# A change to a kernel

A Trainium2 kernel in Tile. Each change is traced through the code before it is run; then its result is given, and at the end why.

## The inputs

From the reference program:

~~~python
D_MODEL = 1024
BATCH = 1
SEQ = 512
DEPTH = 2
N_MIXERS = 3
BLOCK = 128
ROPE_THETA = 500000.0
ROPE_FRAC = 4
EPS = 1e-6
NEG_INF = -1e30
A_HEADS = 8
A_QK_DIM = 128
A_ROPE_DIM = A_QK_DIM // ROPE_FRAC
A_NOPE_DIM = A_QK_DIM - A_ROPE_DIM
A_V_DIM = 128
A_KV_RANK = 256
IDX_HEADS = 16
IDX_DIM = 64
TOPK_MAX = 256
B_HEADS = 16
B_KV_HEADS = 4
B_HEAD_DIM = 64
B_WINDOW = 128
C_HEADS = 8
C_HEAD_DIM = 128
C_BRANCHES = ((128, 1), (512, 4), (2048, 16))
MEM_LEN = 256
MEM_HEADS = 4
MEM_HEAD_DIM = 64
MEM_WIDTH = MEM_HEADS * MEM_HEAD_DIM
D_FF = 2816
CONV_WIDTH = 3
MIX_WIDTH = 1024
OUT_IN = MIX_WIDTH + MEM_WIDTH
A_SPLITS = (A_HEADS * A_QK_DIM, A_KV_RANK, A_ROPE_DIM, IDX_HEADS * IDX_DIM, IDX_DIM, IDX_HEADS, MEM_WIDTH)
B_SPLITS = (B_HEADS * B_HEAD_DIM, B_KV_HEADS * B_HEAD_DIM, B_KV_HEADS * B_HEAD_DIM, MEM_WIDTH)
C_SPLITS = (C_HEADS * C_HEAD_DIM, C_HEADS * C_HEAD_DIM, C_HEADS * C_HEAD_DIM, MEM_WIDTH)
N_A = len(range(0, DEPTH, N_MIXERS))
EXPAND = 2
def setup_inputs(seed=0):
    out = dict(first_inputs(seed))
    for name, value in second_inputs(seed + 1).items():
        if name != "x":
            out[name + "_2"] = value
    return out
def setup_inputs(seed=0):
    import zlib
    import numpy as np
    out = dict(_drawn_inputs(seed))
    spreads = {}
    factors = {'g_mem': 8.0,
     'a_kv_norm': 6.797,
     'b_sinks': 5.94,
     'f_conv_b': 2.875,
     'a_norm_2': 5.295,
     'kv_norm_2': 64.0,
     'cmp_pos_k_2': 58.858,
     'cmp_pos_v_2': 30.176,
     'b_norm_2': 64.0,
     'final_norm_2': 29.799,
     'g_ffn': 3.87}
    for name, (base, spread) in spreads.items():
        noise = np.random.default_rng([zlib.crc32(name.encode()), seed]).standard_normal(out[name].shape)
        drawn = base * np.exp(spread * noise) if base else spread * noise
        out[name] = __import__('jax').numpy.asarray(drawn.astype(out[name].dtype))
    for name, factor in factors.items():
        out[name] = (out[name] * factor).astype(out[name].dtype)
    return out
~~~

## The kernel

This version passes the check below. Parts that the changes do not touch are left out, as marked.

~~~python
from contextlib import ExitStack, contextmanager
import numpy as np
import concourse.bass as bass
import concourse.tile as tile
from concourse import mybir
from concourse._compat import with_exitstack
F32 = mybir.dt.float32
FR = mybir.dt.float32r
I32 = mybir.dt.int32
AF = mybir.ActivationFunctionType
ALU = mybir.AluOpType
AX = mybir.AxisListType
PSUM = bass.MemoryType.PSUM
S = 512
D = 1024
# ... lines 16 to 35 left out
WAIT = object()
LOADED = object()
class Queue:
# ... lines 39 to 43 left out
    def add(self, gen, name=None):
        self.tasks.append([gen, name, 0])
# ... lines 46 to 72 left out
    def fill(self, n):
        while n > 0 and self.tasks and self.step():
            n -= 1
    def until(self, name):
        n = 0
        while any(t[1] == name for t in self.tasks + self.sides):
            n = 0 if self.step() else n + 1
            assert n < 100
    def drain(self):
        n = 0
        while self.tasks or self.sides:
            n = 0 if self.step() else n + 1
            assert n < 100
def run(gen):
    for _ in gen:
        pass
# ... lines 89 to 103 left out
class Kern:
# ... lines 105 to 113 left out
        self.ps_mm = pool("ps_mm", 2, space=PSUM)
# ... lines 115 to 118 left out
        self.wlive, self.wmax = 0, 3
# ... lines 120 to 128 left out
    def more_pages(self, n):
        with self.tc.tile_pool(name="yp", bufs=n) as self.yp:
            self.yfree = n
            yield
    def ysplit(self, src):
        hl = []
        for _ in range(2):
            hl.append(self.yp.tile([128, S], FR, tag="y", name="y") if self.yfree else self.page(FR))
# ... lines 137 to 139 left out
    def page(self, dt=F32):
        return self.pgp.tile([128, S], dt, tag="pg", name="pg")
# ... lines 142 to 144 left out
    def mmt(self):
        return self.ps_mm.tile([128, S], F32, tag="mm", name="mm")
    def anyb(self):
        self.bn += 1
        return (self.mmt, self.tt, self.ot)[self.bn % 3]()
# ... lines 150 to 158 left out
    def split(self, src, hi, lo, he="A", le="V"):
        nc = self.nc
        if he == "A":
            nc.scalar.copy(out=hi, in_=src)
        else:
            nc.vector.tensor_copy(out=hi, in_=src)
        e = nc.vector if le == "V" else nc.gpsimd
        e.tensor_tensor(out=lo, in0=src, in1=hi.bitcast(F32), op=ALU.subtract)
    def mul(self, out, a, b, e="V"):
        (self.nc.vector if e == "V" else self.nc.gpsimd).tensor_tensor(out=out, in0=a, in1=b, op=ALU.mult)
    def add(self, out, a, b, e="V"):
        (self.nc.vector if e == "V" else self.nc.gpsimd).tensor_tensor(out=out, in0=a, in1=b, op=ALU.add)
    def mm(self, out, lhsT, rhs, start, stop):
        self.nc.tensor.matmul(out=out, lhsT=lhsT, rhs=rhs, start=start, stop=stop)
    def mm3(self, out, lh, ll, rh, rl, start, stop):
        self.mm(out, lh, rh, start, False)
        self.mm(out, lh, rl, False, False)
        self.mm(out, ll, rh, False, stop)
    def wload(self, dram, c0, cn):
        nc = self.nc
        raw = self.wrp.tile([128, 1024], F32, tag="wr", name="wr")
        nc.sync.dma_start(out=raw[:, 0:cn], in_=dram[:, c0:c0 + cn])
        hi = self.whp.tile([128, 1024], FR, tag="wh", name="wh")
        lo = self.wlp.tile([128, 1024], FR, tag="wl", name="wl")
        self.wn += 1
        dve = self.lo_dve and self.wn % self.lo_dve == 0
        self.split(raw[:, 0:cn], hi[:, 0:cn], lo[:, 0:cn], "A", "V" if dve else "P")
        return hi, lo
    def proj(self, *args, **kw):
        run(self.proj_g(*args, **kw))
    def proj_g(self, ps, dram, rhs, M=128, chunk=8, K=None, first=0):
        K = (K or len(rhs)) - first
        n = -(-K // chunk)
        per = -(-K // n)
        ws = []
        def load():
            c0 = per * len(ws)
            ws.append(self.wload(dram, (first + c0) * M, (min(K, c0 + per) - c0) * M))
            self.wlive += 1
        for k in range(K):
            if k // per == len(ws):
                load()
                if k == 0:
                    yield LOADED
            while first + k >= len(rhs):
                yield WAIT
            wh, wl = ws[k // per]
            rh, rl = rhs[first + k]
            sl = slice((k % per) * M, (k % per + 1) * M)
            self.mm3(ps, wh[:, sl], wl[:, sl], rh, rl, k == 0, k == K - 1)
            if k % per == 2 and len(ws) < n and self.wlive < self.wmax:
                load()
            if k % per == per - 1 or k == K - 1:
                self.wlive -= 1
            yield
    def setup(self):
# ... lines 215 to 219 left out
        nc.gpsimd.affine_select(out=self.ident, in_=self.ident, pattern=[[1, 128]], compare_op=ALU.is_equal,
                                fill=0.0, base=0, channel_multiplier=-1)
# ... lines 222 to 282 left out
    def sq_add(self, acc, src, g=None, last=False):
# ... lines 284 to 291 left out
    def ms_col(self, acc, nblk, scale, eps=EPS):
        nc = self.nc
        ps = self.st()
# ... lines 295 to 302 left out
    def rsqrt(self, ms):
        n = ms.shape[-1]
        rc = self.sm(n)
# ... lines 306 to 313 left out
        ps = self.st()
        self.mm(ps[:, 0:128 * n], self.ones, dg[:, 0:128 * n], True, True)
        rb = self.page()
        nc.scalar.copy(out=rb[:, 0:128 * n], in_=ps[:, 0:128 * n])
        return rb
    def stats(self, acc, nblk=4, scale=1.0 / D):
        rc = self.rsqrt(self.ms_col(acc, nblk, scale))
        return rc, self.bcast(rc)
    def stats_g(self, acc, n1, n2, nblk, scale, done):
        for _ in range(n1):
            yield WAIT
        rc = self.rsqrt(self.ms_col(acc, nblk, scale))
        for _ in range(n2):
            yield WAIT
        done(rc, self.bcast(rc))
    def norm_g(self, acc, r):
        yield from self.stats_g(acc, 0, 1, 4, 1.0 / D, lambda *a: r.extend(a))
    def opening(self, gens, stats, at=(10, 16)):
        n = 0
        for g in gens:
            for p in g:
                if p is LOADED:
                    continue
                n += 1
                if n in at:
                    next(stats, None)
        run(stats)
    def gsplit(self, x, gname, k):
        nc = self.nc
        g = self.col(gname, k) if isinstance(gname, str) else gname[:, k:k + 1]
        hi, lo = self.page(FR), self.page(FR)
        nc.scalar.activation(out=hi, in_=x, func=AF.Copy, scale=g)
        nc.vector.scalar_tensor_tensor(out=lo, in0=x, scalar=g, in1=hi.bitcast(F32), op0=ALU.mult, op1=ALU.subtract)
        return hi, lo
    def scaled(self, cs, rb, e="V"):
        r = []
        for t in cs:
            p = self.page()
            self.mul(p, t, rb, e)
            r.append(p)
        return r
    def rope(self, ps, cs, masks=(SWAP8,)):
        nc = self.nc
        C, Sn = cs
        sh = self.page()
        n = 128 // len(masks)
        for i, m in enumerate(masks):
            nc.vector.stream_shuffle(out=sh[i * n:(i + 1) * n], in_=ps[i * n:(i + 1) * n], mask=m)
        q = self.page()
        self.mul(q, ps, C)
        self.mul(sh, sh, Sn)
        self.add(q, q, sh)
        return q
    def stack2(self, q, le="V"):
        nc = self.nc
        s0, s1 = self.page(FR), self.page(FR)
# ... lines 370 to 372 left out
        e.tensor_tensor(out=s0[64:128], in0=q[0:64], in1=s0[0:64].bitcast(F32), op=ALU.subtract)
        e.tensor_tensor(out=s1[0:64], in0=q[64:128], in1=s1[64:128].bitcast(F32), op=ALU.subtract)
        return s0, s1
    def rep_split(self, k, r0, hi, lo, le="V"):
        nc = self.nc
        src = k[r0:r0 + 64]
        o = 64 - r0
        nc.scalar.copy(out=hi[r0:r0 + 64], in_=src)
        nc.scalar.copy(out=hi[o:o + 64], in_=src)
        for b in (r0, o):
            (nc.vector if le == "V" else nc.gpsimd).tensor_tensor(out=lo[b:b + 64], in0=src, in1=hi[r0:r0 + 64].bitcast(F32),
                                                                  op=ALU.subtract)
    def score64(self, ps, qs, blk, kh, kl):
        t = slice(128 * blk, 128 * blk + 128)
        self.mm(ps, qs[:, t], kh, True, False)
        self.mm(ps, qs[:, t], kl, False, True)
    def normalise(self, row, r4, segs, e):
        nc = self.nc
        for i, (o, n) in enumerate(segs):
            r = r4[:, i:i + 1]
            if e == "P":
                self.mul(row[:, o:o + n], row[:, o:o + n], r.to_broadcast([128, n]), "P")
            else:
                nc.vector.tensor_scalar(out=row[:, o:o + n], in0=row[:, o:o + n], scalar1=r, scalar2=None, op0=ALU.mult)
    def transpose_rows(self, row, banks):
        nc = self.nc
        th = self.pthp.tile([128, 1280], FR, tag="pth", name="pth")
        tl = self.ptlp.tile([128, 1280], FR, tag="ptl", name="ptl")
        at = 0
        for blocks in banks:
            ps = self.tt()
            for b, o in enumerate(blocks):
                nc.tensor.transpose(out=ps[:, 128 * b:128 * b + 128], in_=row[:, o:o + 128], identity=self.ident)
            n = 128 * len(blocks)
            self.split(ps[:, 0:n], th[:, at:at + n], tl[:, at:at + n])
# ... lines 408 to 412 left out
    def causal_head(self, score, masks, scale, values, gate=None):
# ... lines 414 to 432 left out
        def finish():
# ... lines 434 to 436 left out
            if gate is not None:
                self.mul(r4, r4, gate)
            self.normalise(row, r4, [(ROW_OFF[i], 128 * (i + 1)) for i in range(4)], "P")
# ... lines 440 to 442 left out
    def pv64(self, o, blocks, start, stop):
        n = len(blocks)
        for b, (v, ph, pl, c, w) in enumerate(blocks):
            self.mm(o[:, c:c + w], v, ph, start and b == 0, False)
            self.mm(o[:, c:c + w], v, pl, False, stop and b == n - 1)
    def causal_blocks(self, vs, th, tl):
        return [(vs[j], th[:, PT_OFF[j]:PT_OFF[j] + 512 - 128 * j], tl[:, PT_OFF[j]:PT_OFF[j] + 512 - 128 * j],
# ... lines 450 to 454 left out
    def fsplit(self, src, le="V"):
        hi, lo = self.page(FR), self.page(FR)
        self.split(src, hi, lo, "A", le)
        return hi, lo
    def mem_load(self):
        self.mem_raw = []
        for kk in range(4):
# ... lines 462 to 464 left out
            self.mem_raw.append(p)
    def mem_norm(self):
        nc = self.nc
        raw, acc = self.mem_raw, None
        for p in raw:
            acc = self.sq_add(acc, p)
        self.add(acc[:, 0:256], acc[:, 0:256], acc[:, 256:512])
        hl = []
        for kk in range(4):
            hi, lo = self.page(FR), self.page(FR)
            for a in range(2):
                sl = slice(256 * a, 256 * a + 256)
                g = self.col("g_mem", 2 * kk + a)
                nc.scalar.activation(out=hi[:, sl], in_=raw[kk][:, sl], func=AF.Copy, scale=g)
                nc.vector.scalar_tensor_tensor(out=lo[:, sl], in0=raw[kk][:, sl], scalar=g, in1=hi[:, sl].bitcast(F32),
                                               op0=ALU.mult, op1=ALU.subtract)
                hl.append((hi[:, sl], lo[:, sl]))
        self.mem_hl = hl
        def done(rc, rb):
            self.mem_rc, self.mem_rb = rc, rb
        yield from self.stats_g(acc, 4, 10, 2, 1.0 / D, done)
    def mem_kv(self, layer, done, each):
        nc = self.nc
        kh = [self.page(FR), self.page(FR)]
        kl = [self.page(FR), self.page(FR)]
        for t in range(2):
            ps = self.anyb()
            yield from self.proj_g(ps[:, 0:256], self.d["w_mem_k"][layer, t], self.mem_hl)
            km = self.page()
            self.mul(km[:, 0:256], ps[:, 0:256], self.mem_rb[:, 0:256])
            for a in range(2):
                sl = slice(256 * a, 256 * a + 256)
                self.rep_split(km[:, 0:256], 64 * a, kh[t][:, sl], kl[t][:, sl], "P")
            each()
        vs = [self.page(FR) for _ in range(2)]
        chunks = [self.wload(self.d["w_mem_v"][layer], 1024 * c, 1024) for c in range(2)]
        self.wlive += 2
        yield LOADED
        for b in range(2):
            ps = self.anyb()
            t = slice(128 * b, 128 * b + 128)
            for kk in range(8):
                wh, wl = chunks[kk // 4]
                xh, xl = self.mem_hl[kk]
                w = slice(256 * (kk % 4), 256 * (kk % 4) + 256)
                self.mm3(ps[:, 0:256], xh[:, t], xl[:, t], wh[:, w], wl[:, w], kk == 0, kk == 7)
                if kk == 7:
                    self.wlive -= 1
                yield
            v = vs[b].rearrange("p (h two d) -> p h two d", h=4, two=2)
            src = ps[:, 0:256].rearrange("p (h d) -> p h d", h=4)
            rc = self.mem_rc[:, b:b + 1]
            nc.scalar.activation(out=v[:, :, 0, :], in_=src, func=AF.Copy, scale=rc)
            nc.vector.scalar_tensor_tensor(out=v[:, :, 1, :], in0=src, scalar=rc, in1=v[:, :, 0, :].bitcast(F32),
                                           op0=ALU.mult, op1=ALU.subtract)
            each()
        done(kh, kl, vs)
    def mem_heads(self, qm, kv, out):
        nc = self.nc
        scale = 64 ** -0.5
        kh, kl, vs = kv
        ops = {}
        def head(h):
            t, a = divmod(h, 2)
            sl = slice(256 * a, 256 * a + 256)
            st = {}
            def scores():
# ... lines 532 to 534 left out
                for b in range(2):
                    ps = self.st()
                    for c in range(2):
                        self.score64(ps[:, 256 * c:256 * c + 256], qm[t][a], 2 * b + c, kh[t][:, sl], kl[t][:, sl])
# ... lines 539 to 546 left out
            def finish():
                r4 = self.sm(4)
                nc.vector.reciprocal(out=r4, in_=st["l4"])
                self.normalise(st["row"], r4, [(256 * i, 256) for i in range(4)], "P")
            def transpose():
                st["t"] = self.transpose_rows(st["row"], [[256 * i + 128 * j for i in range(4)] for j in range(2)])
            def values():
                th, tl = st["t"]
                o = self.ot()
                self.pv64(o, [(vs[j].rearrange("p (h d) -> p h d", h=4)[:, h, :], th[:, 512 * j:512 * j + 512],
# ... lines 557 to 560 left out
                if a == 1:
                    out.append(self.fsplit(ops[t]))
            return Head(scores, finish, transpose, values)
        return [head(h) for h in range(4)]
    def out_proj(self, queue, dram, rhs, K, x, gname=None, g2=None, cut=0):
        r = {"x": [], "hl": [], "acc": None, "acc2": None}
        part = {}
        def early(m):
            xm = x(m)
            ps = self.mmt()
            yield from self.proj_g(ps, dram[m], rhs, K=cut)
            part[m] = self.page()
            self.add(part[m], ps, xm)
        def task(m):
            xm = part[m] if cut else x(m)
            ps = self.mmt()
            yield from self.proj_g(ps, dram[m], rhs, K=K, first=cut)
            xn = self.page()
            self.add(xn, ps, xm)
            r["x"].append(xn)
            if gname is not None:
                r["hl"].append(self.gsplit(xn, gname, m))
            r["acc"] = self.sq_add(r["acc"], xn, last=m == 7)
# ... lines 584 to 591 left out
    def mixer_a(self, x, g, pos, put, out_g):
# ... lines 593 to 595 left out
        hl, accs = [], [None, None]
        def first_task(t, bank):
            ps = pst[t] = bank()
            yield from self.proj_g(ps, w[t], hl, K=8)
        banks = [self.mmt, self.tt, self.ot, self.tt, self.ot, self.mmt, self.tt, self.ot, self.mmt]
        queue = Queue(self)
# ... lines 602 to 606 left out
        for m in range(8):
            xm = xs[m]
            hl.append(self.gsplit(xm, g, m))
# ... lines 610 to 615 left out
            if m == 2:
                for _ in range(3):
# ... lines 618 to 620 left out
        run(angles)
        run(first[0])
        run(first[1])
        self.mem_load()
        tabs = self.rope_sin(tabs)
        put("rope", tabs)
        norm = []
        stats = self.stats_g(accs, 0, 1, 4, 1.0 / D, lambda *r: norm.extend(r))
        next(stats)
        run(first[2])
        run(stats)
        rc, rb = norm
        csk = self.scaled(tabs, rb)
        kt = self.rope(pst[8], csk, (SWAP8, SWAP16))
        cs16 = self.scaled_rows(tabs, rb, 0, 96, "V")
        qr[0] = self.rope(pst[0], cs16)
        cs32 = self.scaled_rows(tabs, rb, 96, 128, "P")
        run(first[3])
        for t in range(3, 8):
            queue.add(first_task(t, banks[t]), t)
        kih, kil = self.page(FR), self.page(FR)
        self.rep_split(kt, 0, kih, kil)
        krh, krl = self.page(FR), self.page(FR)
        self.split(kt[96:128], krh[96:128], krl[96:128])
# ... lines 645 to 650 left out
        accs = [None] + [self.page() for _ in range(3)]
# ... lines 652 to 665 left out
        def rotate(t):
            if t < 8:
                qr[t] = self.rope(pst[t], cs16)
# ... lines 669 to 672 left out
        def rounds(n):
            for _ in range(min(n, left[0])):
# ... lines 675 to 685 left out
        def c_task(t):
            ps = self.anyb()
            for n, p in enumerate(self.proj_g(ps, w[17 + t], hl)):
                if n == 4:
                    rounds(1)
                yield p
            c = self.page()
            self.mul(c, ps, rb)
            craw.append(c)
            cacc.append(self.sq_add(None, c))
# ... lines 696 to 698 left out
        def c_norm(rc, crb):
            for t in range(2):
                cn = self.page()
                nc.vector.scalar_tensor_tensor(out=cn, in0=craw[t], scalar=self.col("a_kv_norm", t), in1=crb, op0=ALU.mult, op1=ALU.mult)
                chl.append(self.fsplit(cn))
        qm, qa, kk, vh = [], {}, {}, {}
        def qm_task(t):
            ps = self.anyb()
            yield from self.proj_g(ps, w[19 + t], hl)
            rounds(1)
            q = self.page()
            self.mul(q, ps, rb)
            qm.append(self.stack2(q))
        def q_task(t):
            ps = self.anyb()
            yield from self.proj_g(ps, w[9 + t], hl)
            rounds(1)
            qa[t] = self.fsplit(self.rope(ps, cs32, (SWAP16,)), "P")
        def v_task(hg):
            wh, wl = self.wload(d["a_w_uv"], 1024 * hg, 1024)
            self.wlive += 1
            yield LOADED
            for b in range(4):
                ps = self.anyb()
                t = slice(128 * b, 128 * b + 128)
                for k in range(2):
                    c = slice(512 * k, 512 * k + 512)
                    self.mm3(ps, chl[k][0][:, t], chl[k][1][:, t], wh[:, c], wl[:, c], k == 0, k == 1)
                    yield
                vh[hg, b] = self.fsplit(ps)
            self.wlive -= 1
        def k_task(hg):
            ukh, ukl = self.wload(d["a_w_uk"], 768 * hg, 768)
            self.wlive += 1
            yield LOADED
            for hh in range(4):
                h = 4 * hg + hh
                ps = self.mmt()
                for k in range(2):
                    c = slice((2 * hh + k) * 96, (2 * hh + k) * 96 + 96)
                    self.mm3(ps[0:96], ukh[:, c], ukl[:, c], chl[k][0], chl[k][1], k == 0, k == 1)
                    yield
                kh, kl = self.page(FR), self.page(FR)
                self.split(ps[0:96], kh[0:96], kl[0:96])
                nc.sync.dma_start(out=kh[96:128].bitcast(F32), in_=krh[96:128].bitcast(F32))
                nc.sync.dma_start(out=kl[96:128].bitcast(F32), in_=krl[96:128].bitcast(F32))
                kk[h] = kh, kl
            self.wlive -= 1
# ... lines 747 to 750 left out
        queue.add(self.mem_kv(0, lambda *a: kvm.extend(a), lambda: rounds(1)), "kv")
# ... lines 752 to 756 left out
        queue.until(3)
# ... lines 758 to 760 left out
        for t in range(8):
            indexer(2 * t)
            rotate(t + 2)
            if t < 4:
                queue.until(t + 4)
            else:
                queue.fill(8)
            indexer(2 * t + 1)
            stack(t + 2)
        for i in range(1, 4):
            sl = accs[i][:, 128 * i:128 * i + 128]
            nc.gpsimd.affine_select(out=sl, in_=sl, pattern=[[-1, 128]], compare_op=ALU.is_ge, fill=FILL, base=0,
# ... lines 773 to 776 left out
        def head(h):
            hg, hh = divmod(h, 4)
            def score(sp, i, n):
                while h not in kk:
                    assert queue.step()
                t = slice(128 * i, 128 * i + 128)
                qh, ql = qa[h]
                kh, kl = kk[h]
                self.mm(sp, qh[:, t], kh[:, 0:n], True, False)
                self.mm(sp, qh[:, t], kl[:, 0:n], False, False)
                self.mm(sp, ql[:, t], kh[:, 0:n], False, True)
            def values(th, tl):
                o = self.ot()
                c = slice(128 * hh, 128 * hh + 128)
                for j in range(4):
                    q = slice(PT_OFF[j], PT_OFF[j] + 512 - 128 * j)
                    v = vh[hg, j]
                    self.mm3(o[:, 128 * j:512], v[0][:, c], v[1][:, c], th[:, q], tl[:, q], j == 0, j == 3)
                rhs.append(self.fsplit(o))
            return self.causal_head(score, masks, scale, values)
        queue.until("v")
# ... lines 798 to 800 left out
        res = self.out_proj(queue, d["a_w_out"], rhs, 10, x, out_g, cut=6)
        queue.fill(4)
        pipeline(self.mem_heads(qm, kvm, rhs) + [head(h) for h in range(8)], 3, queue, 5.3)
        queue.drain()
        return res
    def mixer_b(self, x, hl, stats, cs16, kv1, out_g):
# ... lines 807 to 809 left out
        kh, kl = [], []
        pss = [self.anyb() for _ in range(2)]
        norm = []
        self.opening([self.proj_g(pss[t], w[8 + t], hl) for t in range(2)], stats(norm), (8, 13))
        rc, rb = norm
        cs16 = self.scaled_rows(cs16, rb, 0, 96, "V")
        vs = []
        queue = Queue(self)
        qm, qb, rhs = [], {}, []
        def qm_task(t):
            ps = self.anyb()
            yield from self.proj_g(ps, w[10 + t], hl)
            q = self.page()
            self.mul(q, ps, rb)
            qm.append(self.stack2(q))
        def k_rope(t):
            k = self.rope(pss[t], cs16)
            for a in range(2):
                h, l = self.page(FR), self.page(FR)
                self.rep_split(k, 64 * a, h, l)
                kh.append(h)
                kl.append(l)
        def q_task(t):
            ps = self.anyb() if t < 2 else self.mmt()
            yield from self.proj_g(ps, w[t], hl)
            qb[t] = self.stack2(self.rope(ps, cs16), "P")
        ops = {}
        def head(h):
# ... lines 838 to 843 left out
            def scores():
# ... lines 845 to 849 left out
                for i in range(4):
# ... lines 851 to 853 left out
                    self.score64(sp[:, 0:n], qb[t][a], i, kh[g][:, k0:k0 + n], kl[g][:, k0:k0 + n])
# ... lines 855 to 863 left out
            def finish():
# ... lines 865 to 868 left out
                self.normalise(st["row"], r4, list(zip(off, width)), "P")
            def transpose():
                blk = lambda j, i: off[i] + (0 if i == 0 else 128 * (j - i + 1))
                st["t"] = self.transpose_rows(st["row"], [[blk(0, 0), blk(0, 1), blk(2, 2), blk(2, 3)],
                                                          [blk(1, 1), blk(1, 2), blk(3, 3)]])
            def values():
                th, tl = st["t"]
                o = self.ot()
                v = lambda j: vs[j].rearrange("p (g d) -> p g d", g=4)[:, g, :]
# ... lines 878 to 882 left out
                if a == 1:
                    rhs.append(self.fsplit(ops[t]))
# ... lines 885 to 888 left out
        queue.fill(8)
        k_rope(1)
        queue.add(self.nat_v(d["b_w_v"], hl, rc, 4, vs), "v")
        for t in range(8):
            queue.add(q_task(t), "q%d" % t)
        queue.until("v")
        queue.until("q0")
        queue.until("q1")
        res = self.out_proj(queue, d["b_w_out"], rhs, 10, x, out_g, cut=6)
        pipeline(self.mem_heads(qm, kv1, rhs) + [head(h) for h in range(16)], 3, queue, 5)
        queue.drain()
        return res
    def nat_v(self, dram, hl, rc, ng, outs):
        nc = self.nc
        N = 64 * ng
        per = 1024 // N
        chunks = [self.wload(dram, 1024 * c, 1024) for c in range(8 // per)]
        self.wlive += len(chunks)
        yield LOADED
        for b in range(4):
            ps = self.anyb()
            t = slice(128 * b, 128 * b + 128)
            for k in range(8):
                wh, wl = chunks[k // per]
                c = slice(N * (k % per), N * (k % per) + N)
                self.mm3(ps[:, 0:N], hl[k][0][:, t], hl[k][1][:, t], wh[:, c], wl[:, c], k == 0, k == 7)
                yield
            vp = self.page(FR)
            v = vp.rearrange("p (g two d) -> p g two d", g=ng, two=2)
            src = ps[:, 0:N].rearrange("p (g d) -> p g d", g=ng)
            r = rc[:, b:b + 1]
            nc.scalar.activation(out=v[:, :, 0, :], in_=src, func=AF.Copy, scale=r)
            nc.vector.scalar_tensor_tensor(out=v[:, :, 1, :], in0=src, scalar=r, in1=v[:, :, 0, :].bitcast(F32),
                                           op0=ALU.mult, op1=ALU.subtract)
            outs.append(vp)
        self.wlive -= len(chunks)
    def conv3(self, dst, src, w, e="V"):
        nc = self.nc
        nc.vector.scalar_tensor_tensor(out=dst[:, 1:S], in0=src[:, 0:S - 1], scalar=w(1), in1=dst[:, 1:S], op0=ALU.mult, op1=ALU.add)
        nc.vector.scalar_tensor_tensor(out=dst[:, 2:S], in0=src[:, 0:S - 2], scalar=w(0), in1=dst[:, 2:S], op0=ALU.mult, op1=ALU.add)
    def ffn(self, layer, x, hl, stats, out_g, g2=None):
# ... lines 930 to 932 left out
        pss = [self.anyb() for _ in range(4)]
        norm = []
        self.opening([self.proj_g(pss[n], w[t], hl) for n, t in enumerate((0, 22, 1))], stats(norm))
        rb = norm[1]
        for j in range(22):
            ps, ps2 = pss[2 * j:2 * j + 2] if j < 2 else (self.anyb(), self.anyb())
            if j > 1:
                self.proj(ps, w[j], hl)
            a = self.page()
            self.mul(a, ps, rb)
# ... lines 943 to 947 left out
            self.mul(t, t, rb, "P")
            if j:
                self.proj(ps2, w[22 + j], hl)
            self.mul(t, ps2, t)
            y.append(self.ysplit(t))
        queue = Queue(self)
        res = self.out_proj(queue, d["f_w_down"][layer], y, 22, x, out_g, g2=g2)
        queue.drain()
        return res
    def short_conv(self, x, hl, stats, out_g):
        nc, d = self.nc, self.d
        w = d["s_w_in"]
        y = []
        pss = [self.anyb() for _ in range(4)]
        norm = []
        self.opening([self.proj_g(pss[n], w[t], hl) for n, t in enumerate((16, 32, 48, 0))], stats(norm))
        rb, rb2 = norm
        for j in range(16):
            if j:
                pss = [self.anyb() for _ in range(4)]
                self.proj(pss[0], w[16 + j], hl)
            c = self.page()
            self.mul(c, pss[0], rb2)
            if j:
                self.proj(pss[1], w[32 + j], hl)
            self.mul(c, pss[1], c)
            t = self.page()
            cw = lambda i: self.col("scw", 16 * i + j)
            nc.vector.tensor_scalar(out=t, in0=c, scalar1=cw(2), scalar2=None, op0=ALU.mult)
            self.conv3(t, c, cw)
            if j:
                self.proj(pss[2], w[48 + j], hl)
            z = self.page()
            self.mul(z, pss[2], rb)
            nc.scalar.activation(out=z, in_=z, func=AF.Silu)
            self.mul(t, t, rb, "P")
            self.mul(t, t, z, "P")
            if j:
                self.proj(pss[3], w[j], hl)
            self.mul(t, pss[3], t)
            y.append(self.ysplit(t))
        queue = Queue(self)
# ... lines 990 to 1032 stand in the diff
        kch = self.nsap.tile([128, 4, 64], FR, name="kch")
# ... lines 1034 to 1065 stand in the diff
                    self.mm3(ps[0:64, 64 * g:64 * g + 64], hr[m][0][:, c], hr[m][1][:, c], wh[:, 64 * m:64 * m + 64],
                             wl[:, 64 * m:64 * m + 64], m == 0, m == 1)
# ... lines 1068 to 1095 stand in the diff
            for i in range(4):
                nc.tensor.transpose(out=gp[:, 48 * i:48 * i + 48], in_=gf[0:48, 128 * i:128 * i + 128], identity=self.ident[0:48, 0:48])
            hrc = self.sm(4)
            nc.vector.tensor_scalar(out=hrc, in0=rc, scalar1=0.5, scalar2=None, op0=ALU.mult)
            gate = self.nsap.tile([128, 48, 4], F32, name="gate")
            for i in range(4):
# ... lines 1102 to 1108 stand in the diff
                yield from self.proj_g(ps, w[t], hl)
                qf = self.page()
                self.mul(qf, ps, rb)
                u = self.fsplit(qf, "P")
                sh = self.page()
                nc.vector.stream_shuffle(out=sh, in_=qf, mask=SWAP8)
                self.mul(sh, sh, cs16[1])
                qr = self.page()
                self.mul(qr, qf, cs16[0])
                self.add(qr, qr, sh)
                qs[t] = u, self.stack2(qr)
            def z_task(t):
                ps = self.mmt()
                yield from self.proj_g(ps, w[8 + t], hl)
                z = self.page()
                self.mul(z, ps, rb)
                th = self.page()
                nc.scalar.activation(out=th, in_=z, func=AF.Tanh, scale=0.5)
                nc.vector.scalar_tensor_tensor(out=z, in0=th, scalar=1.0, in1=z, op0=ALU.add, op1=ALU.mult)
                zs[t] = z
            def cmp_pair(t):
                g = t // 2
                st = {}
                def scores():
                    while t not in qs:
                        assert queue.step()
                    uh, ul = qs[t][0]
                    sp = self.st()
                    for i in range(4):
                        ti = slice(128 * i, 128 * i + 128)
                        self.mm3(sp[:, 64 * i:64 * i + 64], uh[:, ti], ul[:, ti], kch[:, g, :], kcl[:, g, :], True, True)
                    e = st["e"] = self.rowp.tile([128, 1280], F32, tag="row", name="row")
                    ev = e[:, 0:256].rearrange("p (i a n) -> p i a n", i=4, a=2)
                    self.add(ev, sp[:, 0:256].rearrange("p (i a n) -> p i a n", i=4, a=2),
                             self.kmask.unsqueeze(2).to_broadcast([128, 4, 2, 32]))
# ... lines 1144 to 1147 left out
                    nc.vector.tensor_tensor(out=e8, in0=e8, in1=m8.unsqueeze(2).to_broadcast([128, 8, 32]), op=ALU.subtract)
                    nc.scalar.activation(out=e[:, 0:256], in_=e[:, 0:256], func=AF.Exp, scale=scale)
                    st["l8"] = l8
                def finish():
# ... lines 1152 to 1157 left out
                    self.mul(lv, lv, gate.rearrange("p (h b) i -> p b i h", b=3)[:, 0, :, 2 * t:2 * t + 2])
                    self.mul(e8, e8, l8.unsqueeze(2).to_broadcast([128, 8, 32]))
                def transpose():
# ... lines 1161 to 1164 left out
                    ch, cl = self.page(FR), self.page(FR)
                    self.split(tp[0:64], ch[0:64], cl[0:64])
                    os_[t] = ch, cl
                return Head(scores, finish, transpose, lambda: None)
            def branch(h, br):
                t, a = divmod(h, 2)
                g = t // 2
                kh, kl = ks[br]
                def score(sps, i, n):
                    self.score64(sps, qs[t][1][a], i, kh[g][:, 0:n], kl[g][:, 0:n])
                def values(th, tl):
                    if br == 0:
                        o = ops[h] = self.ot()
                        ch, cl = os_[t]
                        self.mm(o, vc[:, a, g, :], ch[0:64], True, False)
                        self.mm(o, vc[:, a, g, :], cl[0:64], False, False)
                    o = ops[h]
                    v = [vs[br][j].rearrange("p (g d) -> p g d", g=4)[:, g, :] for j in range(4)]
                    self.pv64(o, self.causal_blocks(v, th, tl), False, br == 1)
                    if br == 1:
# ... lines 1185 to 1188 left out
                        if a == 1:
                            while t not in zs:
                                assert queue.step()
                            self.mul(op, op, zs[t])
                            y.append(self.ysplit(op))
                return self.causal_head(score, masks, scale, values, gate[:, 3 * h + 1 + br, :])
            heads = []
            for t in range(8):
# ... lines 1197 to 1199 left out
                heads.append(cmp_pair(t))
                heads += [branch(2 * t + a, br) for a in range(2) for br in range(2)]
            queue.add(z_task(7), "z")
            queue.fill(16)
            res = self.out_proj(queue, d["n_w_out"], y, 8, x_at, out_g, cut=4)
            pipeline(heads, 3, queue, 3.7)
            queue.drain()
            return res
@with_exitstack
def model(ctx, tc, d, out, upto=None):
    nc = tc.nc
    K = Kern(ctx, tc, d, out)
    dram = ctx.enter_context(tc.tile_pool(name="dram", bufs=1, space=bass.MemoryType.DRAM))
# ... lines 1213 to 1223 left out
    three = lambda r: (r["x"], r["hl"], r["acc"])
# ... lines 1225 to 1231 left out
    with K.attention():
        pos = K.page(I32)
        nc.sync.dma_start(out=pos, in_=d["positions"].to_broadcast([128, S]))
        x, hl, acc = three(K.mixer_a(x_in, "g_mix0", pos, put, "g_ffn0"))
        kv1, tabs = got["kv1"], got["rope"]
# ... lines 1237 to 1239 left out
    with K.more_pages(22):
        x, hl, acc = three(K.ffn(0, x, hl, lambda r, a=acc: K.norm_g(a, r), "g_mix1"))
# ... lines 1242 to 1244 left out
    with K.attention():
        kv1 = [kv1(n, FR) for n in range(6)]
        x, hl, acc = three(K.mixer_b(x, hl, lambda r, a=acc: K.norm_g(a, r), [tabs(0), tabs(1)], (kv1[0:2], kv1[2:4], kv1[4:6]), "g_ffn1"))
    if upto == 3:
        return dump(x)
    x = put("x2", x)
    gfa = K.const.tile([128, 8], F32, name="gfa")
    K.mul(gfa, K.col("g_final", 0, 8), K.col("a_norm", 0, 8))
    with K.more_pages(22):
        res = K.ffn(1, x, hl, lambda r, a=acc: K.norm_g(a, r), gfa, g2="g_final")
    x, hl, acc, acc2 = (res[k] for k in ("x", "hl", "acc", "acc2"))
    x3 = []
    def stats4(r):
        r1 = K.rsqrt(K.ms_col(acc, 4, 1.0 / D))
        ms2 = K.ms_col(acc2, 4, 1.0 / D, 0.0)
        K.mul(ms2, ms2, r1)
        K.mul(ms2, ms2, r1)
        nc.vector.tensor_scalar(out=ms2, in0=ms2, scalar1=EPS, scalar2=None, op0=ALU.add)
        r12 = K.rsqrt(ms2)
        K.mul(r12, r12, r1)
        yield
        rb = K.bcast(r12)
        rb2 = K.page()
        K.mul(rb2, rb, rb)
        rb1 = K.bcast(r1)
        r.extend([rb, rb2])
        for m in range(8):
            p = K.page()
            nc.scalar.activation(out=p, in_=x[m], func=AF.Copy, scale=K.col("g_final", m))
            K.mul(p, p, rb1, "P")
            x3.append(p)
        x3[:] = [put("x3", x3)]
    with K.more_pages(22):
# ... lines 1278 to 1290 stand in the diff
    for m in range(8):
        p = K.page()
        nc.scalar.activation(out=p, in_=x[m], func=AF.Copy, scale=K.col("final_norm", m))
        xg.append(p)
    _, rb = K.stats(acc)
    for m in range(8):
        K.mul(xg[m], xg[m], rb, "P" if m % 4 == 3 else "V")
        nc.sync.dma_start(out=out[128 * m:128 * m + 128], in_=xg[m])
def _stat(w, m=128):
    k, n = w.shape
    t = -(-n // m)
    if t * m != n:
        w = np.concatenate([w, np.zeros((k, t * m - n), w.dtype)], axis=1)
    return np.ascontiguousarray(w.reshape(k // 128, 128, t, m).transpose(2, 1, 0, 3).reshape(t, 128, (k // 128) * m))
def _mov(w):
    k, n = w.shape
    return np.ascontiguousarray(w.reshape(k // 128, 128, n).transpose(1, 0, 2).reshape(128, (k // 128) * n))
def _cols(v):
    return np.ascontiguousarray(np.asarray(v).reshape(-1, 128).T)
def _inv(rot):
    return THETA ** (-np.arange(0, rot, 2, dtype=np.float32) / np.float32(rot)).astype(np.float32)
def _arrays(i):
    f = np.float32
    i = {k: np.asarray(v) for k, v in i.items()}
    d = {}
    d["xT"] = np.ascontiguousarray(i["x"][0].T)
    d["memT"] = np.ascontiguousarray(i["mem"][0].T)
    d["positions"] = np.ascontiguousarray(i["positions"])
    par = np.zeros((128, NPAR), f)
    def put(name, a):
        c, w = _COLS[name]
# ... lines 1322 to 1332 left out
    put("b_norm", _cols(i["b_norm_2"][0]))
# ... lines 1334 to 1357 left out
    q, ckv, kr, qi, ki, wi, qm = np.split(w, np.cumsum([1024, 256, 32, 1024, 64, 16]), axis=1)
# ... lines 1359 to 1366 left out
    back = lambda o: np.concatenate([o[1024:], o[:1024]], axis=0)
    d["a_w_out"] = _stat(back(i["a_w_out"][0]))
    w = i["b_w_in"][0]
    q, k, v, qm = np.split(w, [1024, 1280, 1536], axis=1)
    d["b_w_in"] = _stat(np.concatenate([q, k, qm], axis=1))
    d["b_w_v"] = _mov(v)
    d["b_w_out"] = _stat(back(i["b_w_out"][0]))
# ... lines 1374 to 1380 left out
    d["w_kv"] = _stat(np.concatenate([kv[:, 0], kv[:, 1], kv[:, 2], kv[:, 4]], axis=1))
    d["w_kv_v"] = np.stack([_mov(kv[:, 3]), _mov(kv[:, 5])])
# ... lines 1383 to 1385 left out
    d["cmp_w2_k"] = _mov(np.concatenate([w2, w2], axis=1))
    d["cmp_w2_v"] = _mov(i["cmp_w2_v_2"])
    w = i["b_w_in_2"][0]
    d["n_w_in"] = _stat(np.concatenate([w[:, 0:1024], w[:, 1072:]], axis=1))
    d["n_w_gate"] = _stat(w[:, 1024:1072], 48)[0]
    d["n_w_out"] = _stat(i["b_w_out_2"][0])
    return d
def kernel(**inputs):
    import concourse.bacc as _bacc
    from concourse.bass_utils import run_bass_kernel_spmd as _run
# ... lines 1396 to 1403 left out
~~~

## The check

Each version is built for the chip and then run in the instruction-level simulator with its race detector on. The run must end, and the outputs must be finite and agree with the reference within bounds. A version can fail by a data race, a semaphore race, a deadlock, NaN or inf, wrong values, a read of memory that it has not written, or a refusal by the build. The simulator fills memory that was never written with NaN and refuses most reads of bytes that still belong to an earlier tile. Tile gives a tile its slot at its first write; tiles of one tag take their slots in the order in which the code first writes them, while other ready work may be reordered; a deadlock over slots is found when the kernel is built. The race detector takes semaphore waits and drains, with what follows from them, as order. Queue order serves between TensorE's matmuls and transposes, except in the row-tile case below; on another engine it does not order a compute instruction's write after an earlier compute instruction's read, whatever the distance. It also counts as data races, when nothing orders them, two engines on one PSUM bank and 32-partition quadrant, reads included; two matmuls from different row tiles of one tiling mode into one bank and quadrant; and two Pool instructions in which different Q7 cores both read or both write the same 16 partitions, the cores being counted from each operand's start partition. A wait on an engine's compute instruction covers its earlier compute instructions. Most reads of SBUF or PSUM bytes last written under another tensor's name are refused, padding included.

## Change 1, to the kernel above

~~~diff
--- before.py
+++ after.py
@@ -990,43 +990,46 @@
         res = self.out_proj(queue, d["s_w_out"], y, 16, x, out_g)
         queue.drain()
         return res
-    def compress(self, name, tiles, hl, rb):
-        nc, d = self.nc, self.d
-        r = [self.cmpp.tile([128, 2, 544], F32, tag="cr", name="cr") for _ in range(2)]
-        for t in range(2):
-            nc.vector.memset(r[t][:, :, 511:544], 0.0)
-            ps = self.mmt()
-            self.proj(ps, d["w_kv"][tiles + t], hl)
-            for a in range(2):
-                p = slice(64 * a, 64 * a + 64)
-                self.mul(r[t][0:64, a, 0:512], ps[p], rb[p])
-                self.mul(r[t][64:128, a, 0:511], ps[p, 1:512], rb[p, 1:512])
+    def windows(self, r, a_ps, rb):
+        nc = self.nc
+        nc.vector.memset(r[:, :, 511:544], 0.0)
+        for a in range(2):
+            p = slice(64 * a, 64 * a + 64)
+            self.mul(r[0:64, a, 0:512], a_ps[p], rb[p])
+            self.mul(r[64:128, a, 0:511], a_ps[p, 1:512], rb[p, 1:512])
+    def blocks(self, name, r):
         pos = self.col("pos_" + name, 0, 16)
         blk = []
         for pa in range(4):
             f = self.page()
             for t in range(2):
-                src = r[t]
                 out = f.rearrange("p (a g n) -> p g a n", a=4, g=4)[:, 2 * t:2 * t + 2]
                 for a in range(2):
-                    v = src[:, a, 8 * pa:8 * pa + 512].rearrange("p (n s) -> p s n", s=16)[:, 0:8:2, :]
+                    v = r[t][:, a, 8 * pa:8 * pa + 512].rearrange("p (n s) -> p s n", s=16)[:, 0:8:2, :]
                     self.add(out[:, a], v, pos[:, 4 * pa:4 * pa + 4].unsqueeze(2).to_broadcast([128, 4, 32]))
             blk.append(self.fsplit(f))
-        hid = []
+        return blk
+    def hidden(self, name, blk, hid):
+        nc = self.nc
         for m in range(2):
-            ps = self.mmt()
+            ps = self.anyb()
             for c in range(2):
-                wh, wl = self.wload(d["cmp_w1_" + name][m], 1024 * c, 1024)
+                wh, wl = self.wload(self.d["cmp_w1_" + name][m], 1024 * c, 1024)
+                self.wlive += 1
+                if m == 0 and c == 0:
+                    yield LOADED
                 for k in range(8):
                     a = 8 * c + k
                     bh, bl = blk[a // 4]
                     cs = slice(128 * (a % 4), 128 * (a % 4) + 128)
                     self.mm3(ps[:, 0:128], wh[:, 128 * k:128 * k + 128], wl[:, 128 * k:128 * k + 128], bh[:, cs], bl[:, cs], a == 0, a == 15)
+                    if k % 2:
+                        yield
+                self.wlive -= 1
             hg = self.page()
             nc.scalar.activation(out=hg[:, 0:128], in_=ps[:, 0:128], func=AF.Gelu_apprx_tanh)
             hid.append(hg)
-        return hid
-    def nsa(self, x_at, hl, hb, rc, rb, cs16, out_g):
+    def nsa(self, x_at, hl, hb, stats, cs16, out_g):
         nc, d = self.nc, self.d
         scale = 64 ** -0.5
         w = d["w_kv"]
@@ -1034,32 +1037,60 @@
         kcl = self.nsap.tile([128, 4, 64], FR, name="kcl")
         for t in (kch, kcl):
             nc.vector.memset(t.bitcast(F32), 0.0)
-        with self.tc.tile_pool(name="cmp", bufs=2) as self.cmpp:
-            hid = self.compress("k", 0, hl, rb)
-            wh, wl = self.wload(d["cmp_w2_k"], 0, 256)
-            ps = self.mmt()
+        vc = self.nsap.tile([64, 2, 4, 128], FR, name="vc")
+        nc.vector.memset(vc.bitcast(F32), 0.0)
+        queue = Queue(self)
+        ks = [([], []), ([], [])]
+        vs = [[], []]
+        norm, wk, wv, hid = [], [], [], {"k": [], "v": []}
+        def windows_task(t, r):
+            ps = self.anyb()
+            yield from self.proj_g(ps, w[t], hl)
+            self.windows(r[t % 2], ps, rb)
+            if t == 3:
+                blk["v"].extend(self.blocks("v", wv))
+        def key_task(b, t):
+            ps = self.anyb()
+            yield from self.proj_g(ps, w[4 + 2 * b + t], hl)
+            k = self.rope(ps, scs)
+            kh, kl = ks[b]
+            for a in range(2):
+                h, l = self.page(FR), self.page(FR)
+                self.rep_split(k, 64 * a, h, l)
+                kh.append(h)
+                kl.append(l)
+        def key_out():
+            hs = []
             for m in range(2):
                 hh, hlo = self.page(FR), self.page(FR)
-                self.split(hid[m][:, 0:128], hh[:, 0:128], hlo[:, 0:128])
+                self.split(hid["k"][m][:, 0:128], hh[:, 0:128], hlo[:, 0:128])
+                hs.append((hh, hlo))
+            wh, wl = self.wload(d["cmp_w2_k"], 0, 256)
+            yield LOADED
+            for _ in range(6):
+                yield WAIT
+            ps = self.anyb()
+            for m in range(2):
                 c = slice(128 * m, 128 * m + 128)
-                self.mm3(ps[:, 0:128], wh[:, c], wl[:, c], hh[:, 0:128], hlo[:, 0:128], m == 0, m == 1)
+                self.mm3(ps[:, 0:128], wh[:, c], wl[:, c], hs[m][0][:, 0:128], hs[m][1][:, 0:128], m == 0, m == 1)
             for a in range(2):
                 p = slice(64 * a, 64 * a + 64)
                 src = ps[p, 0:128].rearrange("p (g n) -> p g n", g=4)
                 self.split(src, kch[p, :, 32 * a:32 * a + 32], kcl[p, :, 32 * a:32 * a + 32])
-            vc = self.nsap.tile([64, 2, 4, 128], FR, name="vc")
-            nc.vector.memset(vc.bitcast(F32), 0.0)
-            hid = self.compress("v", 2, hl, rb)
-            wh, wl = self.wload(d["cmp_w2_v"], 0, 128)
+        def value_out():
             hr = []
             for m in range(2):
                 hh, hlo = self.page(FR), self.page(FR)
-                src = hid[m][:, 0:128].rearrange("p (g n) -> p g n", g=4).unsqueeze(2).to_broadcast([128, 4, 2, 32])
+                src = hid["v"][m][:, 0:128].rearrange("p (g n) -> p g n", g=4).unsqueeze(2).to_broadcast([128, 4, 2, 32])
                 o4 = lambda t: t[:, 0:256].rearrange("p (g r n) -> p g r n", g=4, r=2)
-                self.nc.vector.tensor_copy(out=o4(hh), in_=src)
-                self.nc.vector.tensor_tensor(out=o4(hlo), in0=src, in1=o4(hh.bitcast(F32)), op=ALU.subtract)
+                nc.vector.tensor_copy(out=o4(hh), in_=src)
+                nc.vector.tensor_tensor(out=o4(hlo), in0=src, in1=o4(hh.bitcast(F32)), op=ALU.subtract)
                 hr.append((hh, hlo))
-            ps = self.mmt()
+            wh, wl = self.wload(d["cmp_w2_v"], 0, 128)
+            yield LOADED
+            for _ in range(6):
+                yield WAIT
+            ps = self.anyb()
             for g in range(4):
                 for m in range(2):
                     c = slice(64 * g, 64 * g + 64)
@@ -1068,28 +1099,41 @@
             for a in range(2):
                 p = slice(32 * a, 32 * a + 32)
                 self.split(ps[p, 0:256].rearrange("p (g d) -> p g d", g=4), vc[p, a, :, 0:64], vc[p, a, :, 64:128])
+        with self.tc.tile_pool(name="cmp", bufs=2) as cmpp:
+            for r in (wk, wv):
+                r += [cmpp.tile([128, 2, 544], F32, tag="cr", name="cr") for _ in range(2)]
+            pss = [self.anyb() for _ in range(2)]
+            self.opening([self.proj_g(pss[t], w[t], hl) for t in range(2)], stats(norm), (8, 13))
+            rc, rb = norm
+            scs = self.scaled(cs16, rb, "P")
+            blk = {"v": []}
+            for t in range(2, 4):
+                queue.add(windows_task(t, wv), "w")
+            for t in range(2):
+                self.windows(wk[t], pss[t], rb)
+            queue.fill(6)
+            blk["k"] = self.blocks("k", wk)
+            for t in range(2):
+                queue.add(key_task(0, t))
+            queue.add(self.hidden("k", blk["k"], hid["k"]), "hk")
+            for t in range(2):
+                queue.add(key_task(1, t))
+            queue.until("hk")
+            queue.add(key_out(), "kc")
+            queue.until("w")
+            queue.add(self.hidden("v", blk["v"], hid["v"]), "hv")
+            queue.add(self.nat_v(d["w_kv_v"][0], hl, rc, 4, vs[0]), "v")
+            queue.add(self.nat_v(d["w_kv_v"][1], hl, rc, 4, vs[1]), "v")
+            queue.until("hv")
+            queue.add(value_out(), "vc")
+            queue.until("v")
+            hl = hb()
         with self.more_pages(3):
-            ks = []
-            scs = self.scaled(cs16, rb, "P")
-            for t0 in (4, 6):
-                kh, kl = [], []
-                for t in range(2):
-                    ps = self.mmt()
-                    self.proj(ps, w[t0 + t], hl)
-                    k = self.rope(ps, scs)
-                    for a in range(2):
-                        h, l = self.page(FR), self.page(FR)
-                        self.rep_split(k, 64 * a, h, l)
-                        kh.append(h)
-                        kl.append(l)
-                ks.append((kh, kl))
-            vs = [[], []]
-            for b in range(2):
-                run(self.nat_v(d["w_kv_v"][b], hl, rc, 4, vs[b]))
-            hl = hb()
             w = d["n_w_in"]
-            ps = self.mmt()
-            self.proj(ps[0:48], d["n_w_gate"], hl, M=48)
+            ps = self.anyb()
+            gates = self.proj_g(ps[0:48], d["n_w_gate"], hl, M=48)
+            queue.add(gates)
+            queue.drain()
             gf = self.page()
             nc.scalar.copy(out=gf[0:48], in_=ps[0:48])
             gp = self.tt()
@@ -1102,7 +1146,6 @@
                 nc.scalar.activation(out=gate[:, :, i], in_=gp[:, 48 * i:48 * i + 48], func=AF.Tanh, scale=hrc[:, i:i + 1])
             nc.vector.tensor_scalar(out=gate, in0=gate, scalar1=0.25, scalar2=0.25, op0=ALU.mult, op1=ALU.add)
             masks = [self.cmask[:, 384 - 128 * i:512] for i in range(4)]
-            queue = Queue(self)
             y, qs, zs, ops, os_ = [], {}, {}, {}, {}
             def q_task(t):
                 ps = self.mmt()
@@ -1278,13 +1321,13 @@
         x, hl, acc = three(K.short_conv(lambda m: x3[0](m), hl, stats4, "kv_norm"))
     if upto == 5:
         return dump(x)
-    rc, rb = K.stats(acc)
     back = put("x4", x)
     with K.attention():
         cs = [K.page(), K.page()]
         for n in range(2):
             nc.sync.dma_start(out=cs[n], in_=d["rope2"][n])
-        x, _, acc = three(K.nsa(back, hl, lambda: [K.gsplit(x[m], "b_norm", m) for m in range(8)], rc, rb, cs, None))
+        x, _, acc = three(K.nsa(back, hl, lambda: [K.gsplit(back(m), "b_norm", m) for m in range(8)],
+                               lambda r, a=acc: K.norm_g(a, r), cs, None))
     if upto == 6:
         return dump(x)
     xg = []
~~~

### Trace

1. The hunks in order.
   - `compress` splits into `windows` (tag `cr`, PSUM to SBUF), `blocks` (pages) and `hidden` (a generator that loads weights and uses an `anyb` bank).
   - `nsa` takes `stats` in place of `rc, rb`. `vc` is allocated and cleared before the `cmp` pool opens, and one `Queue` is built at the top.
   - New tasks are `windows_task`, `key_task`, `key_out` and `value_out`. Key projections move from `mmt` to `anyb`.
   - The `cmp` pool (bufs=2) now holds four `cr` tiles, `wk` and `wv`.
   - The gate projection goes through the queue, which is then drained. The later `queue = Queue(self)` is removed.
   - `model` drops `K.stats(acc)`, passes `K.norm_g`, and `hb` reads `back(m)` instead of `x[m]`.

2. Statistics. `opening` gets two `proj_g` generators. With K=8 and chunk=8, n=1 and per=8, so each gives LOADED and eight plain yields, 16 counted. At n=8 the first `next(stats)` runs `rsqrt(ms_col(...))` and stops at the single WAIT (n2=1). At 13 the second runs `done(rc, self.bcast(rc))` and ends, which `next(stats, None)` absorbs. `run(stats)` then does nothing, and `rc, rb = norm` unpacks two values. The default `a=acc` binds the short_conv accumulator before `x, _, acc` is assigned. `scs` and every `windows` call come after that line.

3. Slots of `cr`: can four tiles in two slots lock? First writes are the memsets in `windows`. Task 2 is added to the queue before `self.windows(wk[t], ...)`, but adding runs no body that reaches a memset. wk[0] and wk[1] are therefore written first. `queue.fill(6)` advances six steps. The first windows task has eight plain yields before its `self.windows`, so wv[0] is not written there, whether or not LOADED counts. `blocks("k", wk)` then emits all reads of wk. Only in `until("hk")` does wv[0] get its memset, and it waits for wk[0]'s readers, all earlier in code. Those readers need nothing of wv. No cycle forms.

4. Bytes of `cr`. The memset covers columns 511 to 543 of both halves. The muls fill 0..511 on partitions 0–63 and 0..510 on 64–127. Column 511 of the lower half is rewritten after the memset, a tracked overlap on one tile. The furthest slice ends at 8*3+512=536, below 544. For wv, `r[t % 2]` gives 0 for t=2 and 1 for t=3; `blocks("v", wv)` runs after the t=3 windows. That t=2 finished first rests on the queue serving tasks in order; `step` is left out. These tasks yield no WAIT, since `hl` has all eight entries.

5. Closures. `windows_task` and `key_task` read `w` and `hl`, both later rebound. `hl = hb()` follows `queue.until("v")`, and both names are evaluated as each task starts. All those tasks are queued ahead of the "v" tasks, and `nat_v` got `hl` as an argument at the add. `value_out` reads neither name, so it may remain pending past the rebinding. `blk` is assigned before the first `fill`; `hidden("v", blk["v"], ...)` is created after `until("w")`, and the list is filled in place.

6. Is `hid` complete when read? `key_out` is added after `until("hk")`, which loops until that task is gone, so both `hid["k"]` entries exist. `value_out` follows `until("hv")` likewise. `value_out` can run after the `cmp` pool closes, yet it touches pages, weights, a bank and `vc` in `nsap`, never `cr`. `queue.drain()` completes it before heads read `vc`. `kch` is likewise written under that drain at the latest.

7. PSUM. `hidden` keeps its `ps` open over yields while `key_out` may interleave its own group. Each has a separate tile, and the Trainium skill, on PSUM, says `first_mm` clears only the bank it writes. Live tiles do not share a bank under Tile. Could bank slots lock? At most the current task's bank and one waiting task's bank are open. `key_out` calls `anyb` after its WAITs and issues its six matmuls without a yield, so its bank does not depend on finishing the other group. `value_out` does the same with sixteen products. `ps[0:48]` may come from the same tag as `gp = self.tt()`; even then `gf` is copied out first.

8. Weights. `key_out` and `value_out` call `wload` without raising `wlive`. Can this starve? Suppose key_task(1,0), key_task(1,1), `key_out` and hidden-v chunk 0 are all loaded ahead. A load lacking a slot waits for matmuls on an earlier tile. Those matmuls need tiles already loaded, and `key_out`'s need `hid["k"]`, split before its load. `nat_v` needs two adjacent tiles, as in mixer_b. In `hidden`, chunk c is used up before chunk c+1 is loaded. So this likely costs time only. The pool sizes are left out.

9. Pages. The old peak near the key and value phase: hl 16, x 8 (held for `hb`), ks 16, vs 8, cs 2, scs 2, rb 1, making 53. New, at hidden "v": hl 16, blk v 8, ks 16, cs 2, scs 2, rb 1, makes 45, plus four split pages and up to four `hid` pages in passing, again 53 at the extreme. At hidden "k": 16+8+8+8+5+2=47. At `nat_v`, blk v is free: 16+16+8+5 plus four to six, 49 to 51. x no longer stays. `hb` loads eight pages through `back`, as the old hl pages become free. Demand does not clearly exceed the passing version; short temporaries wait for readers that are already issued.

10. `back(m)`. `x_at` already takes this same object as `x(m)` in `out_proj`, so it yields a page. `put("x4", x)` writes it beforehand, and Tile tracks the DRAM tile. The values equal `x[m]` in fp32.

11. Progress and operands. `until` asserts n < 100 fruitless steps; `key_out` and `value_out` give six WAITs each, so even alone they stay far below. After `drain` both lists are empty, so reuse of the queue for heads starts clean; other fields of `Queue` are left out. Engines are unchanged: PSUM reads stay on DVE and ACT, and `scaled(..., "P")` reads only SBUF. The matmul operand shapes and accumulate order are as before.

12. Weighing. The riskiest access is wv taking wk's slots; it closes because `blk["k"] = self.blocks("k", wk)` comes before the queue reaches any wv write. The residual risk lies in unseen pool sizes and `Queue.step`, for pages above all. No printed line leads to a fault, so a pass is forecast.

Verdict before the run: it passes the check (chance of passing: 80 in 100).

### Result

The version passed the check.

## Why change 1 passed

A near version deadlocked:

~~~text
DeadlockException: Deadlock detected!
Tile pg_14250 (needed by I-14253, InstTensorTensor from kernel.py::383) is waiting for a slot of tag 'pg' (without tag= or offset=, a tile's tag is its name) of pool 'pg' (bufs=51); all of that tag's slots are held by pg_13198, pg_13200, pg_13201, pg_13269, pg_13271, pg_13272, pg_13341, pg_13343, pg_13344, pg_13413, pg_13415, pg_13416, pg_13485, pg_13487, pg_13488, pg_13557, pg_13559, pg_13560, pg_13629, pg_13631, pg_13632, pg_13692, pg_13694, pg_13695, pg_13723, pg_13724, pg_13806, pg_13817, pg_13819, pg_13951, pg_13952, pg_13960, pg_13961, pg_13969, pg_13970, pg_13978, pg_13979, pg_14019, pg [cut]
[cut]
~~~

From that version to this one:

~~~diff
--- before.py
+++ after.py
@@ -1327,5 +1327,5 @@
         for n in range(2):
             nc.sync.dma_start(out=cs[n], in_=d["rope2"][n])
-        x, _, acc = three(K.nsa(back, hl, lambda: [K.gsplit(x[m], "b_norm", m) for m in range(8)],
+        x, _, acc = three(K.nsa(back, hl, lambda: [K.gsplit(back(m), "b_norm", m) for m in range(8)],
                                lambda r, a=acc: K.norm_g(a, r), cs, None))
     if upto == 6:
~~~

The change could most easily have broken on slots of tag `pg`. Tile gives a slot at the first write, and a page stays held until its last reader. The lambda with `back(m)` loads the eight x pages again when `hl = hb()` runs, so none is held while `nsa` builds its keys.

The near version read `x[m]` there, which kept eight pages alive until `hb()`. The message shows eight triples at the head of the held list, 24 pages: likely x, hi and lo for each m. Then come two, one and two more, likely `cs`, `rb` and `scs`.

Next come four pairs nine numbers apart, which fits one `blk` list and not two; then `pg_14019`, 40 after the last pair, fits the first `h` of `key_task(0, 0)`. Counting tiles and instructions along the code puts the pairs at `blk["v"]` and `pg_14250` at `key_task(1, 0)`, after `hidden("k", ...)` has let go of `blk["k"]`. There the 29, plus eight in `blk["v"]`, eight in `ks[0]` and two in `hid["k"]`, make 47. The rotated k, the first `h` and `l` and the second `h` make 51, the pool's `bufs=51`. The second `l` finds no slot. Its first write is the `tensor_tensor` of `rep_split`, which counting the printed lines places at the message's line 383. The x pages wait for `hb()`, whose `gsplit` itself first writes pages, later in the code; slots of one tag are given in code order, so the build finds a cycle.

With `back(m)` the same point needs 44. The rule comes from the message and the check's text.

On a chip. No chip run of this version is shown, and a pass in the simulator leaves that open.

The trace in hindsight. The forecast was right. Step 9 decided it with "x no longer stays", but weighed it loosely.

False in step 9: the old peak "making 53". `scs` is last read by the last key rope, before `nat_v` fills `vs`, so the peak is at most 16+8+16+8+2+1=51, the size of the pool. "53 at the extreme" overstates too: with ks at 16, `scs` is dead, and a peak of 53 could not fit 51. Its "16+16+8+5" counts `scs` again; without it the sum is 43.

False in step 7: "sixteen products". `value_out` issues eight `mm3`, 24 matmuls.

Steps 4, 7, 8, 10 and 11 lean on unprinted `step`, `put` or pool sizes. The pass settles the doubt over pages, and over bank and weight slots in this build.

To carry over. When a change moves work ahead of the last reader of long-lived pages, count the live pages of that tag at each new first write, and check whether a closure such as `hb` keeps old pages alive until a later call.
